# A change to a kernel

A Trainium2 kernel in raw Bass. Each change is traced through the code before it is run; then its result is given, and at the end why.

## The inputs

From the reference program:

~~~python
D_MODEL = 1024
BATCH = 1
SEQ = 512
DEPTH = 1
S5_GROUPS = 16
S5_GROUP_DIM = 16
S5_WIDTH = S5_GROUPS * S5_GROUP_DIM
S5_STATE = 64
S5_DT_MIN = 1e-3
S5_DT_MAX = 1e-1
MLSTM_HEADS = 4
MLSTM_HEAD_DIM = 96
MLSTM_WIDTH = MLSTM_HEADS * MLSTM_HEAD_DIM
MLSTM_CHUNK = 128
CONV_WIDTH = 4
FOX_HEADS = 6
FOX_HEAD_DIM = 64
FOX_WIDTH = FOX_HEADS * FOX_HEAD_DIM
FOX_BLOCK = 128
N_BRANCHES = 3
FFN_HIDDEN = -(-8 * D_MODEL // (3 * 256)) * 256
EPS = 1e-6
IN_SIZES = (S5_WIDTH,
            MLSTM_WIDTH,
            MLSTM_WIDTH,
            MLSTM_WIDTH,
            MLSTM_HEADS,
            MLSTM_HEADS,
            FOX_WIDTH,
            FOX_WIDTH,
            FOX_WIDTH,
            FOX_HEADS,
            N_BRANCHES * D_MODEL)
N_IN = S5_WIDTH + 3 * MLSTM_WIDTH + 2 * MLSTM_HEADS + 3 * FOX_WIDTH + FOX_HEADS + N_BRANCHES * D_MODEL
kernel_name = 'hybrid_s5_mlstm_fox_adaln'
~~~

The reference program's inputs, by name, type and shape:

~~~text
x: float32 [1, 512, 1024]
c: float32 [1, 1024]
mod_w: float32 [1, 1024, 6144]
mod_b: float32 [1, 6144]
norm1_g: float32 [1, 1024]
norm2_g: float32 [1, 1024]
w_in: float32 [1, 1024, 5646]
b_in: float32 [1, 5646]
s5_a_re: float32 [1, 16, 64]
s5_a_im: float32 [1, 16, 64]
s5_log_dt: float32 [1, 16]
s5_b_re: float32 [1, 16, 64, 16]
s5_b_im: float32 [1, 16, 64, 16]
s5_c_re: float32 [1, 16, 16, 64]
s5_c_im: float32 [1, 16, 16, 64]
s5_d: float32 [1, 256]
s5_w_glu: float32 [1, 256, 256]
mlstm_conv_w: float32 [1, 4, 384]
mlstm_conv_b: float32 [1, 384]
mlstm_wq: float32 [1, 4, 96, 96]
mlstm_wk: float32 [1, 4, 96, 96]
mlstm_norm_g: float32 [1, 384]
w_up_s5: float32 [1, 256, 1024]
w_up_mlstm: float32 [1, 384, 1024]
w_up_fox: float32 [1, 384, 1024]
w_out: float32 [1, 1024, 1024]
ffn_w1: float32 [1, 1024, 2816]
ffn_w3: float32 [1, 1024, 2816]
ffn_w2: float32 [1, 2816, 1024]
final_g: float32 [1024]
~~~

## The kernel

This version passes the check below. Parts that the changes do not touch are left out, as marked.

~~~python
import math
from contextlib import ExitStack
import concourse.bass as bass
from concourse import mybir
F32 = mybir.dt.float32
F32R = mybir.dt.float32r
I32 = mybir.dt.int32
ALU = mybir.AluOpType
ACT = mybir.ActivationFunctionType
AX = mybir.AxisListType
P = 128
D = 1024
KB = D // P
L = 512
NT = L // P
# ... lines 16 to 19 left out
NS5 = S5W // GD * NST // P
MH, MD = 4, 96
MW = MH * MD
FH, FD = 6, 64
FW = FH * FD
NEG = -1.0e30
MAGIC = 1.5 * 2.0 ** 23
TWO_PI = 2.0 * math.pi
# ... lines 28 to 33 stand in the diff
OFF_FQ = OFF_MF + MH
OFF_FF = OFF_FQ + 3 * FW
# ... lines 36 to 41 left out
NA = len(A_CHUNKS)
COL0 = {"u": 0, "mqk": OFF_MQK, "mv": OFF_MQK + MW, "mo": OFF_MQK + 2 * MW,
        "fq": OFF_FQ, "fk": OFF_FQ + FW, "fv": OFF_FQ + 2 * FW, "g": OFF_G}
V_N1, V_N2, V_MOD, V_BIN, V_CW, V_CB, V_NG, V_D = 0, 8, 16, 64, 108, 120, 123, 126
VB = {"u": 0, "mqk": 2, "mv": 5, "mo": 8, "fq": 11, "fk": 14, "fv": 17, "g": 20}
S_UP = NA
S_OUT = S_UP + KB
S_F1 = S_OUT + KB
# ... lines 50 to 53 left out
PJ = [0, 512, 896, 1152]
def bcast(ap, n):
    return ap.unsqueeze(2).broadcast_to([ap.shape[0], ap.shape[1], n])
def build(nc, x, c, mod_w, mod_b, norm1_g, norm2_g, w_in, b_in, a_re, a_im, log_dt, b_re, b_im,
# ... lines 58 to 60 left out
    with es:
        base = (nc.sbuf_base + 127) // 128 * 128
        KiB = 1024
        def at(name, shape, dt, kib):
            return nc.alloc_sbuf_tensor_at(name, shape, dt, offset=base + int(kib * KiB))
        def sem(name):
            return es.enter_context(nc.semaphore(name))
        small = [0.0]
        def sm(name, cols, dt=F32, parts=P):
            t = at(name, [parts] + list(cols), dt, small[0])
            size = 4
            for n in cols:
                size *= n
            small[0] += (size + 31) // 32 * 32 / KiB
            return t
        ident = sm("ident", [P])
        negmask = sm("negmask", [P])
        ones = sm("ones", [P])
        vec = sm("vec", [P])
        s5c = sm("s5c", [P])
        modc = sm("modc", [48])
        gs1 = sm("gs1", [KB])
        gs2 = sm("gs2", [KB])
        cf = sm("cf", [KB])
        sp = sm("sp", [26, NS5])
        spi = sm("spi", [NS5], I32)
        th_hi_r = sm("th_hi_r", [NS5], F32R)
        fbias = sm("fbias", [1])
        bq8 = sm("bq8", [3])
        ngh = sm("ngh", [3])
        ssq = sm("ssq", [NT])
        rstd = sm("rstd", [NT])
# ... lines 93 to 98 stand in the diff
        gt = sm("gt", [NT, 36])
        emt = sm("emt", [NT, MH])
        mden = sm("mden", [2, NT])
        mrms = sm("mrms", [NT * MH])
# ... lines 103 to 106 left out
        h_hi = at("h_hi", [P, KB, L], F32R, 7)
        h_lo = at("h_lo", [P, KB, L], F32R, 23)
# ... lines 109 to 115 left out
        tab_c = at("tab_c", [P, NS5, L], F32, 67)
        tab_s = at("tab_s", [P, NS5, L], F32, 83)
# ... lines 118 to 120 left out
        xnT = at("xnT", [P, KB, L], F32, 99)
        hs = at("hs", [P, 2, L], F32, 121)
# ... lines 123 to 129 left out
        X = 131
# ... lines 131 to 134 left out
        tmpa = at("tmpa", [P, 2, L], F32, X + 6.5)
        ctmp = at("ctmp", [P, L], F32, X + 11.5)
        tpos = at("tpos", [P, L], F32, X + 11.5)
# ... lines 138 to 141 left out
        bpad = at("bpad", [P, 2176], F32, X + 21.5)
        pf = at("pf", [P, 2, L], F32, X + 21.5)
        pt = at("pt", [P, 2, L], F32, X + 25.5)
        Z = X + 29.5
# ... lines 146 to 154 left out
        modB = at("modB", [P, 2, KB, 512], F32, Z)
        fcum = at("fcum", [10, L], F32, Z + 36.125)
        rows1 = at("rows1", [P, P], F32, Z + 36.125)
        rows2 = at("rows2", [P, P], F32, Z + 36.625)
# ... lines 159 to 165 stand in the diff
        tmpp = at("tmpp", [P, L], F32, Z + 44.125)
        macc = at("macc", [P, 2, 256], F32, Z + 44.125)
        modrow = at("modrow", [1, 2, 512], F32, Z + 32.125)
        assert Z + 46.125 <= 207.5
# ... lines 170 to 177 left out
        XT = Z + 12.125
        xtok2 = at("xtok2", [P, NT, D], F32, XT)
        xT = at("xT", [P, KB, L], F32, XT + 16)
# ... lines 181 to 184 left out
        htmp = at("htmp", [P, 4, L], F32, 123)
        htm2 = at("htm2", [P, 4, L], F32, 131)
# ... lines 187 to 189 left out
        sil = at("sil", [P, 2, L], F32, 159)
        aa = at("aa", [P, 2, L], F32, 163)
# ... lines 192 to 197 stand in the diff
        assert 171 <= XT
        ps = [es.enter_context(nc.psum_tensor(f"bank{i}", [P, 512], F32)) for i in range(8)]
        s_const = sem("constants_ready")
# ... lines 201 to 213 left out
        dve_step = sem("dve_step")
# ... lines 215 to 218 left out
        s_modd = sem("mod_first_summed_dve")
# ... lines 220 to 225 left out
        s_modmm = sem("mod_piece_multiplied")
# ... lines 227 to 229 left out
        s_modc = sem("mod_columns_ready")
        s_ssq = sem("x_square_sums")
        s_std = sem("std_ready")
        s_xn = sem("x_normalised")
# ... lines 234 to 245 stand in the diff
        s_btc = sem("s5_b_copied")
# ... lines 247 to 260 left out
        s_rt = sem("token_rows_ready")
# ... lines 262 to 272 left out
        s_ms = sem("mlstm_scores")
# ... lines 274 to 284 left out
        s_nft = sem("fox_forget_rows")
# ... lines 286 to 298 left out
        s_x2t = sem("x_retransposed")
# ... lines 300 to 305 left out
        s_sq = sem("squares_ready")
# ... lines 307 to 315 stand in the diff
        s_alo = sem("act_lo_ready")
# ... lines 317 to 323 left out
        def win_cols(kind, i):
            c0 = COL0[kind] + P * i
# ... lines 326 to 342 left out
        assert S_F1 % 4 == 1 and S_F2 % 4 == 1
        (DT, MAG, EM1, ANG, TH, KQ, SN, SH, CM1, PP, QQ, DEN, CR, CI, T1, T2, THP, TLO, POL,
         T3) = range(20)
# ... lines 346 to 357 stand in the diff
            sp_.dma_start(rows2[96:104, :], row_view(c[0], 8)).then_inc(s_rows, 16)
# ... lines 359 to 361 left out
            for src, n, r in ROWS1[5:]:
                sp_.dma_start(rows1[r:r + n, :], src).then_inc(s_rows1, 16)
# ... lines 364 to 398 left out
            for e in range(2 * KB):
# ... lines 400 to 413 left out
                for d in range(12):
# ... lines 415 to 420 left out
                    if d >= 4:
# ... lines 422 to 428 stand in the diff
            with sp_.Fori(0, NF // 2) as i:
                for u in range(4):
                    s = S_F1 + u
# ... lines 432 to 451 left out
        def _(pool):
# ... lines 453 to 461 left out
            nc.gpsimd.iota(tpos[:], pattern=[[1, L]], base=0, channel_multiplier=0,
                           allow_small_or_imprecise_dtypes=True).then_inc(s_const, 1)
            nc.gpsimd.memset(wqk[:], 0.0).then_inc(s_pad, 1)
            T, TS = nc.gpsimd.tensor_tensor, nc.gpsimd.tensor_scalar
# ... lines 466 to 468 left out
            T(w0, w0, bcast(cf[:], 512), ALU.mult).then_inc(s_modp, 1)
# ... lines 470 to 496 stand in the diff
            for i in range(NS5):
                s_, c_ = tab_s[:, i], tab_c[:, i]
                pool.wait_ge(s_buc, i + 1)
                pool.wait_ge(s_tab, 2 * (i + 1))
# ... lines 501 to 507 left out
            for h in range(MH):
                for j in range(NT):
                    pool.wait_ge(s_mp, NT * h + j + 1)
                    dst = pm[:, PJ[j]:PJ[j] + P]
                    nc.gpsimd.affine_select(out=dst, in_=dst, compare_op=ALU.is_ge, fill=0.0, base=0,
                                            pattern=[[1, P]], channel_multiplier=-1).then_inc(s_mk, 1)
            for e in range(2, 18):
# ... lines 515 to 520 left out
                if 0 <= n < KB:
                    pool.wait_ge(s_up, 3 * (n + 1))
                    b = n % 2
                    T(mt[b][:, 0], mt[b][:, 0], mt[b][:, 1], ALU.add).then_inc(s_sum, 1)
                    pool.wait_ge(s_sum, 2 * n + 1)
                    T(mt[b][:, 0], mt[b][:, 0], mt[b][:, 2], ALU.add).then_inc(s_sum, 1)
                n = e - 11
                if n >= 1:
                    pool.wait_ge(s_sq, n + 1)
                    if n == 1:
                        T(sqa[:], sq[:, 0], sq[:, 1], ALU.add).then_inc(s_sqa, 1)
# ... lines 532 to 544 stand in the diff
                T(g2w[:, :, 0:n], g2w[:, :, 0:n], bcast(cf[:], n), ALU.mult).then_inc(s_g2, 1)
                for half in (4, 2, 1):
                    step2 += 1
                    pool.wait_ge(s_g2, step2)
                    dst = g2w[:, 0:half, 0:n] if half > 1 else g2a[:, c0:c0 + n]
# ... lines 550 to 552 left out
                    T(dst, a, b, ALU.add).then_inc(s_g2, 1)
# ... lines 554 to 564 left out
        def _(act):
            steps = [0]
            def link(ins):
                steps[0] += 1
                ins.then_inc(act_step, 1)
                act.wait_ge(act_step, steps[0])
# ... lines 571 to 581 left out
            A(rstd[:], ssq[:], ACT.Sqrt, bias=epst[:, 0:1], scale=1.0 / D).then_inc(s_std, 1)
            act.wait_ge(s_scal, 1)
# ... lines 584 to 596 stand in the diff
                    act.wait_ge(w_mm, s - 2)
                A(whi[:, s % 3], raw[:, s % 4], ACT.Copy).then_inc(w_hi, 1)
            def evac(s):
                kind, i = A_CHUNKS[s]
                src = ps[s % 2]
                act.wait_ge(w_mm, s + 1)
                if kind == "f":
                    act.wait_ge(s_small, 16 * 16)
                    A(fz[:], src[0:36, :], ACT.Identity, bias=fbias[0:36, 0:1]).then_inc(s_evac, 1)
# ... lines 606 to 608 left out
                if kind in ("u", "mqk", "fk"):
                    dst = {"u": y5, "mqk": mqk, "fk": kf}[kind]
# ... lines 611 to 619 left out
                elif kind == "fq":
                    act.wait_ge(s_pad, 4)
                    A(qpad[0:FD, 2 * i, :], src[0:FD, :], ACT.Identity, bias=bq8[0:FD, i:i + 1],
                      scale=FD ** -0.5)
# ... lines 624 to 650 left out
            def fox_exp(n):
# ... lines 652 to 655 left out
                ln = P * (t + 1)
                A(pf[:, n % 2, 0:ln], ps[3 + n % 2][:, 0:ln], ACT.Exp, bias=nmx[:, n % 2:n % 2 + 1],
                  accum_out=rsum[:, n:n + 1]).then_inc(s_fe, 1)
            def fox_hi(t):
                act.wait_ge(s_foc, t + 1)
                A(yf_hi[:, :, t * P:(t + 1) * P], fox[:, :, t * P:(t + 1) * P], ACT.Copy).then_inc(s_yhi, 1)
            def row_copy(n):
                act.wait_ge(s_mrow, n + 1)
                A(modrow[:, n], ps[4 + n][0:1, :], ACT.Copy).then_inc(s_mrowc, 1)
            for k in range(KB):
                act.wait_ge(s_xt, k + 1)
                A(xnT[:, k], ps[k % 4][:], ACT.Copy).then_inc(s_xnc, 1)
            table(0)
# ... lines 669 to 689 stand in the diff
                    A(lf[:], lf[:], ACT.Ln, bias=1.0).then_inc(s_ln, 1)
                if t - 3 in S5_AT:
                    i = S5_AT.index(t - 3)
# ... lines 693 to 695 left out
                    else:
                        act.wait_ge(s_hlo, KB)
# ... lines 698 to 773 left out
                n = t - S_OUT - 3
                if 0 <= n < KB:
                    act.wait_ge(s_col, n + 1)
# ... lines 777 to 787 stand in the diff
            for s in range(S_F1, S_F1 + 2):
# ... lines 789 to 800 stand in the diff
            def silu_pair(i, u):
                n = i * 2 + u
                act.wait_ge(w_mm, n * 2 + (S_F1 + 1))
                A(sil[:, u], ps[2 * u][:], ACT.Silu).then_inc(s_sil, 1)
                act.wait_ge(s_h2, n + (KB + 1))
                A(a_hi[:, bass.ds(n, 1), :].rearrange("p a b -> p (a b)"), aa[:, u], ACT.Copy).then_inc(s_ahi, 1)
# ... lines 807 to 848 left out
        def _(dve):
            V = nc.vector
            steps = [0]
            def link(ins):
                steps[0] += 1
                ins.then_inc(dve_step, 1)
                dve.wait_ge(dve_step, steps[0])
# ... lines 856 to 866 left out
            def c_(n):
                return sp[:, n]
            are, aim, ldt = s5c[:, 0:8], s5c[:, 32:40], s5c[:, 64:72]
            def tt(o, a, b, op):
                link(V.tensor_tensor(o, a, b, op))
            def ts(o, a, s1, s2, op0, op1=None):
                link(V.tensor_scalar(o, a, s1, s2, op0, op1) if op1 is not None
                     else V.tensor_scalar(o, a, s1, None, op0))
            def stt(o, a, s1, b, op0, op1):
                link(V.scalar_tensor_tensor(out=o, in0=a, scalar=s1, in1=b, op0=op0, op1=op1))
# ... lines 877 to 897 left out
            tt(c_(ANG), c_(DT), aim, ALU.mult)
            ts(c_(KQ), c_(ANG), 1.0 / TWO_PI, MAGIC, ALU.mult, ALU.add)
            ts(c_(KQ), c_(KQ), MAGIC, None, ALU.subtract)
            for part in (C1, C2, C3):
# ... lines 902 to 911 stand in the diff
                V.tensor_scalar(xtok[:, t], xtok[:, t], rstd[:, t:t + 1], None, ALU.mult).then_inc(s_xn, 1)
            dve.wait_ge(t_rows, 2)
            V.tensor_copy(vec[:], ps[5][:, 0:P]).then_inc(t_cols, 1)
            dve.wait_ge(t_cols, 2)
            fq0 = V_BIN + VB["fq"]
            V.tensor_scalar(bq8[:], vec[:, fq0:fq0 + 3], FD ** -0.5, None, ALU.mult).then_inc(s_halfb, 1)
            V.tensor_scalar(ngh[:], vec[:, V_NG:V_NG + 3], 0.5, None, ALU.mult).then_inc(s_halfb, 1)
            g0, o0 = V_BIN + VB["g"], V_BIN + VB["mo"]
            V.tensor_scalar(hb[:, 0:24], vec[:, g0:g0 + 24], 0.5, None, ALU.mult).then_inc(s_halfb, 1)
# ... lines 921 to 942 left out
            def spread(t, q, ut, half):
                b0 = (q * NS5 + 4 * ut) * P
# ... lines 945 to 947 left out
            for q in range(2):
                tt(b3[0], bsrc[:, q], cr, ALU.mult)
                tt(b3[1], bsrc[:, 1 - q], ci, ALU.mult)
                for ut in range(2):
                    for half in range(2):
                        rows = slice(64 * half, 64 * half + 64)
                        V.tensor_tensor(spread(bpad, q, ut, half), b3[0][rows, 4 * ut:4 * ut + 4],
# ... lines 955 to 975 stand in the diff
                dve.wait_ge(s_ct, 1)
# ... lines 977 to 989 stand in the diff
            ts(w2m[:, 0], w2m[:, 0], cf[:, 0:1], None, ALU.mult)
            for k in range(1, KB):
# ... lines 992 to 995 left out
                else:
# ... lines 997 to 1003 stand in the diff
                                ALU.subtract).then_inc(w_lo, 1)
            lo(0)
            lo(1)
            dve.wait_ge(s_mod1, 4)
            V.tensor_tensor(modc[:, 0:16], ps[7][:, 0:16], vec[:, V_MOD:V_MOD + 16], ALU.add).then_inc(s_modc, 1)
            dve.wait_ge(s_modc, 1)
            V.scalar_tensor_tensor(out=gs1[:], in0=modc[:, 8:16], scalar=1.0, in1=vec[:, V_N1:V_N1 + 8],
                                   op0=ALU.add, op1=ALU.mult).then_inc(s_modc, 1)
# ... lines 1012 to 1021 stand in the diff
                if i >= 2:
                    dve.wait_ge(s_ymm, i - 1)
                pr, pi = pa[:, i % 2, 0], pa[:, i % 2, 1]
                link(V.tensor_tensor(pr, tab_c[:, i], bu[:, 0], ALU.mult))
# ... lines 1026 to 1042 left out
            def forget_rows():
# ... lines 1044 to 1047 left out
                link(V.tensor_tensor_scan(fcum[:], ones[0:10, 0:1].broadcast_to([10, L]), lf[:], 0.0,
                                          ALU.mult, ALU.add))
                link(V.tensor_copy(rt[0:MH, :], fz[32:36, :]))
                link(V.tensor_tensor(rt[0:MH, :], rt[0:MH, :], fcum[0:MH, :], ALU.subtract))
# ... lines 1052 to 1058 stand in the diff
                    return vec[:, V_CW + 3 * tap + i:V_CW + 3 * tap + i + 1]
                link(V.tensor_scalar(cx[:, i], mqk[:, i], wc(3), vec[:, V_CB + i:V_CB + i + 1],
# ... lines 1061 to 1077 left out
            def m_weight(h):
                for j in range(NT):
                    dve.wait_ge(s_ms, NT * h + j + 1)
                    dve.wait_ge(s_me, NT * h + j + 1)
                    b, c0 = m_bank[j]
# ... lines 1083 to 1109 left out
                                       op0=ALU.add, op1=ALU.mult).then_inc(s_hm, 1)
            def nft_row(t):
# ... lines 1112 to 1119 stand in the diff
                dve.wait_ge(s_fs, n + 1)
                if n >= 2:
# ... lines 1122 to 1125 left out
            def fox_out(t):
                dve.wait_ge(s_fe, FH * (t + 1))
                link(V.reciprocal(rinv[:, FH * t:FH * t + FH], rsum[:, FH * t:FH * t + FH]))
# ... lines 1129 to 1134 stand in the diff
            def fox_out_copy(t):
                dve.wait_ge(s_fot, t + 1)
                V.tensor_copy(fox[:, :, t * P:(t + 1) * P],
                              ps[5][:, 0:FW].rearrange("p (i n) -> p i n", n=P)).then_inc(s_foc, 1)
            def fox_lo(t):
                dve.wait_ge(s_yhi, 5 + t + 1)
                sl = slice(t * P, (t + 1) * P)
                V.tensor_tensor(yf_lo[:, :, sl], fox[:, :, sl], yf_hi[:, :, sl].bitcast(F32),
                                ALU.subtract).then_inc(s_ylo, 1)
            def merge_lo(n):
                dve.wait_ge(s_mhi, n + 1)
                V.scalar_tensor_tensor(out=m_lo[:, n], in0=mt[n % 2][:, 0], scalar=0.5,
                                       in1=m_hi[:, n].bitcast(F32), op0=ALU.mult,
                                       op1=ALU.subtract).then_inc(s_mlo, 1)
            def residual(n, bank, g0):
# ... lines 1150 to 1161 stand in the diff
                    dve.wait_ge(s_rtt, 1)
                    V.tensor_copy(gt[:].rearrange("p t n -> p (t n)"), ps[6][:, 0:NT * 36]).then_inc(s_gt, 1)
# ... lines 1164 to 1174 left out
                if t in (14, 22):
                    ut = (t - 14) // 8
# ... lines 1177 to 1195 left out
                if t == 38:
                    for i in range(2):
                        dve.wait_ge(s_yhi, i + 1)
                        V.scalar_tensor_tensor(out=ys_lo[:, i], in0=y5[:, i], scalar=0.5,
                                               in1=ys_hi[:, i].bitcast(F32), op0=ALU.mult,
                                               op1=ALU.subtract).then_inc(s_ylo, 1)
# ... lines 1202 to 1206 left out
                if t == 42:
                    for i in range(3):
                        dve.wait_ge(s_yhi, 2 + i + 1)
# ... lines 1210 to 1217 stand in the diff
                    fox_max(2 * p + 1)
                if t in (39, 42, 45):
# ... lines 1220 to 1241 left out
                        merge_lo(n)
                if t == S_OUT + 3:
# ... lines 1244 to 1249 stand in the diff
                        dve.wait_ge(s_modc, 3)
                        dve.wait_ge(s_x2c, KB)
                    dve.wait_ge(w_mm, S_OUT + n + 1)
                    residual(n, n % 2, 16)
                for d in range(12):
                    if MOD_AT[d] == t - S_UP - 2:
                        dve.wait_ge(s_mhalf, d + 1)
                        if d >= 2:
                            dve.wait_ge(s_modmm, d - 1)
                        V.tensor_reduce(macc[:, d % 2], modr[MOD_SLOT[d]][:, 0:4].rearrange("p k n -> p n k"),
                                        AX.X, ALU.add).then_inc(s_mred, 1)
            for n in range(S_F1 - 3 - S_OUT, KB):
# ... lines 1262 to 1287 stand in the diff
                dve.wait_ge(s_sil, n + 1)
                dve.wait_ge(w_mm, n * 2 + (S_F1 + 2))
                V.tensor_tensor(aa[:, u], sil[:, u], ps[2 * u + 1][:], ALU.mult).then_inc(s_h2, 1)
                dve.wait_ge(s_h2, n + (KB + 1))
                dve.wait_ge(s_ahi, n + 1)
                V.tensor_tensor(dst(a_lo), aa[:, u], dst(a_hi).bitcast(F32), ALU.subtract).then_inc(s_alo, 1)
# ... lines 1294 to 1336 left out
        def _(pe):
# ... lines 1338 to 1366 left out
            def mod_columns(j, rows):
                for i in range(4):
                    ins = mm(ps[7][:, 4 * j + i:4 * j + i + 1], rows[:, i * P:(i + 1) * P],
                             ones[0:rows.shape[0], 0:1], start=True, stop=True)
                ins.then_inc(s_mod1, 1)
# ... lines 1372 to 1382 stand in the diff
                b_transposes(g)
            pe.wait_ge(s_modp, 4)
# ... lines 1385 to 1399 stand in the diff
            def s5_bu(i):
                if i == 0:
                    pe.wait_ge(s_btc, 4)
                    pe.wait_ge(s_evac, A_CHUNKS.index(("u", 1)) + 1)
# ... lines 1404 to 1406 left out
                mm(ps[4][:], bT[:, 1, i, :], y5[:, i // 4], start=True, stop=True).then_inc(s_bu, 1)
            def s5_y(i):
# ... lines 1409 to 1414 left out
                for q in range(2):
                    b0 = (q * NS5 + i) * P
# ... lines 1417 to 1442 left out
            def m_scores(h):
                if h:
                    pe.wait_ge(s_md, NT * h)
                else:
# ... lines 1447 to 1453 stand in the diff
                for j in range(NT):
                    b, c0 = {0: (3, 0), 1: (4, 0), 3: (4, 384), 2: (7, 0)}[j]
                    mm(ps[b][:, c0:c0 + L - P * j], kr[:, h % 2, j * P:(j + 1) * P], qr[:, h % 2, j * P:L],
                       start=True, stop=True).then_inc(s_ms, 1)
            def m_numerators(h):
# ... lines 1459 to 1462 left out
                for t in range(NT):
                    for j in range(t + 1):
                        c0 = PJ[j] + P * (t - j)
# ... lines 1466 to 1486 left out
            def fox_scores(n):
                t, h = divmod(n, FH)
                ln = P * (t + 1)
                pe.wait_ge(s_nft, t + 1)
                if n >= 2:
                    pe.wait_ge(s_fe, n - 1)
                else:
# ... lines 1494 to 1500 stand in the diff
            def fox_transposes(n, outs):
# ... lines 1502 to 1505 left out
                else:
                    pe.wait_ge(s_mh, MH)
# ... lines 1508 to 1578 left out
            for s in range(NA):
# ... lines 1580 to 1585 stand in the diff
                    ins = split_mm(ps[s % 2][:], whi[:, s % 3, k], wlo[:, s % 4, k], h_hi[:, k], h_lo[:, k],
# ... lines 1587 to 1591 left out
            def late_mod(e):
                for d in range(12):
                    if MOD_AT[d] == e:
                        pe.wait_ge(s_mred, d + 1)
                        for i in range(2):
                            col = 2 * d + i
                            dst = ps[5][:, col:col + 1] if col < 8 else ps[7][:, col - 8:col - 7]
                            ins = mm(dst, macc[:, d % 2, i * P:(i + 1) * P], ones[:, 0:1], start=True, stop=True)
                        ins.then_inc(s_modmm, 1)
            for n in range(KB):
                s = S_UP + n
# ... lines 1603 to 1654 left out
            mm(ps[2][:], ones[:], dg[:].rearrange("p t n -> p (t n)"), start=True, stop=True).then_inc(s_rb, 1)
            with pe.Fori(0, NF // 2) as i:
                for u in range(2):
                    for w in range(2):
                        s = S_F1 + 2 * u + w
                        pe.wait_ge(w_lo, i * 4 + (s + 1))
                        if w == 0:
# ... lines 1662 to 1668 stand in the diff
            pe.wait_ge(s_g2, 12)
            for m in range(KB):
                ins = mm(ps[7][:, 16 + m:17 + m], g2a[:, m * P:(m + 1) * P], ones[:, 0:1], start=True, stop=True)
# ... lines 1672 to 1686 left out
            for g in range(2 * NT):
                half, t = divmod(g, NT)
# ... lines 1689 to 1720 left out
~~~

## The check

Each version is built for the chip and then run in the instruction-level simulator with its race detector on. The run must end, and the outputs must be finite and agree with the reference within bounds. A version can fail by a data race, a semaphore race, a deadlock, NaN or inf, wrong values, a read of memory that it has not written, or a refusal by the build. The simulator fills memory that was never written with NaN and refuses most reads of bytes that still belong to an earlier tile. The race detector takes semaphore waits and drains, with what follows from them, as order. Queue order serves between TensorE's matmuls and transposes, except in the row-tile case below; on another engine it does not order a compute instruction's write after an earlier compute instruction's read, whatever the distance. It also counts as data races, when nothing orders them, two engines on one PSUM bank and 32-partition quadrant, reads included; two matmuls from different row tiles of one tiling mode into one bank and quadrant; and two Pool instructions in which different Q7 cores both read or both write the same 16 partitions, the cores being counted from each operand's start partition. A wait on an engine's compute instruction covers its earlier compute instructions. Most reads of SBUF or PSUM bytes last written under another tensor's name are refused, padding included.

## Change 1, to the kernel above

~~~diff
--- before.py
+++ after.py
@@ -28,6 +28,7 @@
 C1 = 6.28125
 C2 = 0.0019352436065673828
 C3 = TWO_PI - C1 - C2
+TURN = 6.2831850
 OFF_MQK = S5W
 OFF_MI = S5W + 3 * MW
 OFF_MF = OFF_MI + MH
@@ -93,6 +94,7 @@
         epst = sm("epst", [1])
         halfpi = sm("halfpi", [1])
         warm = sm("warm", [1])
+        sel = sm("sel", [10], F32R)
         warm2 = sm("warm2", [1])
         ldt2 = sm("ldt2", [2])
         hb = sm("hb", [27])
@@ -159,7 +161,8 @@
         negm = at("negm", [MH, L], F32, Z + 38.125)
         bsrc = at("bsrc", [P, 2, NS5, GD], F32, Z + 38.125)
         bbar = at("bbar", [P, 2, NS5 * GD], F32, Z + 39.125)
-        nft = at("nft", [10, 2, L], F32, Z + 40.125)
+        nft = at("nft", [42, 2, L], F32R, Z + 40.125)
+        negr = at("negr", [36, L], F32R, Z + 42.125)
         tmpc = at("tmpc", [P, L], F32, Z + 40.125)
         cdup = at("cdup", [P, 2, 2, 2, NST], F32, Z + 42.125)
         fo = at("fo", [P, FW], F32, Z + 44.125)
@@ -192,6 +195,7 @@
         sq2 = at("sq2", [P, 2, L], F32, 159)
         sqa2 = at("sqa2", [P, L], F32, 163)
         gfin = at("gfin", [P, D], F32, 167)
+        x1g = at("x1g", [P, KB, L], F32, XT)
         g2w = at("g2w", [P, KB, 384], F32, XT + 4)
         g2a = at("g2a", [P, D], F32, XT)
         otok = at("otok", [P, NT, D], F32, 71)
@@ -234,12 +238,12 @@
         s_xt = sem("x_transposed")
         s_xnc = sem("x_transposed_copied")
         s_hhi = sem("h_hi_ready")
+        s_hs = sem("h_in_float32")
         s_hlo = sem("h_lo_ready")
         s_evac = sem("w_in_chunk_out")
         s_scal = sem("s5_scalar_inputs")
         s_trig = sem("s5_trig")
         s_ang = sem("s5_angles")
-        s_angp = sem("s5_angle_steps_pool")
         s_tab = sem("s5_tables")
         s_bpad = sem("s5_b_placed")
         s_bt = sem("s5_b_transposed")
@@ -307,9 +311,12 @@
         s_sqa = sem("squares_accumulated")
         s_sqmm = sem("squares_summed")
         s_dg = sem("rstd_diagonal")
+        s_gs2 = sem("scale2_ready")
+        s_x1g = sem("x1_scaled")
         s_rb = sem("rstd_broadcast")
         s_h2 = sem("x1_and_act_products")
-        s_hf = sem("h2_in_float32")
+        s_hf = sem("h2_hi_ready")
+        s_hlop = sem("h2_lo_ready_pool")
         s_halfb = sem("scaled_biases_ready")
         s_sil = sem("silu_ready")
         s_ahi = sem("act_hi_ready")
@@ -346,12 +353,12 @@
         S5_AT = [3 + 2 * i for i in range(NS5)]
         MQK_AT = [18 + 3 * h for h in range(MH)]
         FOX_AT = 31
-        TAB0 = 4
         MOD_AT = (3, 4, 5, 7, 8, 9, 10, 11, 11, 12, 12, 13)
         MOD_SLOT = (0, 1, 2, 3, 4, 5, 2, 6, 7, 8, 3, 4)
-        MOD_BASE = 2 * KB * P
+        MOD_COL = (2048, 2304, 2560, 2816, 4096, 4352, 4608, 4864, 3072, 3328, 3584, 3840)
+        H2_POOL = (2, 5)
+        BT_BANK = (2, 3, 6, 1)
         FBANK = (0, 1, 2, 3, 7, 4, 5, 0)
-        ANG_STEPS = 9
         @block.sync
         def _(sp_):
             sp_.wait_ge(s_zero, 1)
@@ -422,7 +429,7 @@
                         sp_.wait_ge(s_mprod, d - 3)
                     if MOD_SLOT[d] in MOD_SLOT[:d]:
                         sp_.wait_ge(s_mred, MOD_SLOT[:d].index(MOD_SLOT[d]) + 1)
-                    c0 = MOD_BASE + 256 * d
+                    c0 = MOD_COL[d]
                     sp_.dma_start(modr[MOD_SLOT[d]][:], mod_w[:, c0:c0 + 256].rearrange("(k p) n -> p k n", p=P)
                                   ).then_inc(m_loaded[d % 4], 16)
             sp_.dma_start(gfin[:], final_g.rearrange("(a n) -> a n", a=1).broadcast_to([P, D])).then_inc(s_gf, 16)
@@ -470,27 +477,6 @@
             for n, half in enumerate((4, 2, 1)):
                 pool.wait_ge(s_modp, n + 1)
                 T(w0[:, 0:half], w0[:, 0:half], w0[:, half:2 * half], ALU.add).then_inc(s_modp, 1)
-            pool.wait_ge(s_scal, 3)
-            step = 0
-            def then_wait(ins, last=False):
-                nonlocal step
-                step += 1
-                ins.then_inc(s_angp, 1)
-                if not last:
-                    pool.wait_ge(s_angp, step)
-            for i in range(TAB0, NS5):
-                ta, r, u = tab_s[:, i], tab_c[:, i], tmpp[:]
-                then_wait(TS(ta, tpos[:], sp[:, THP, i:i + 1], MAGIC, ALU.mult, ALU.add))
-                TS(r, ta, MAGIC, -C1, ALU.subtract, ALU.mult).then_inc(s_angp, 1)
-                step += 1
-                then_wait(TS(u, tpos[:], th_hi_r[:, i:i + 1].bitcast(F32), None, ALU.mult))
-                then_wait(T(r, r, u, ALU.add))
-                then_wait(TS(u, ta, MAGIC, -(C2 + C3), ALU.subtract, ALU.mult))
-                then_wait(T(r, r, u, ALU.add))
-                then_wait(TS(u, tpos[:], sp[:, TLO, i:i + 1], None, ALU.mult))
-                then_wait(T(r, r, u, ALU.add))
-                then_wait(TS(r, r, -3.1415925, 3.1415925, ALU.max, ALU.min), True)
-            assert step == ANG_STEPS * (NS5 - TAB0)
             pool.wait_ge(s_mod1, 4)
             nc.gpsimd.memset(vm[:, :, :, MD], 1.0).then_inc(s_pad, 1)
             nc.gpsimd.memset(qpad[:], 0.0).then_inc(s_pad, 1)
@@ -532,13 +518,13 @@
                     else:
                         pool.wait_ge(s_sqa, n - 1)
                         T(sqa[:], sqa[:], sq[:, n % 2], ALU.add).then_inc(s_sqa, 1)
-            for k in range(KB):
+            for k in H2_POOL:
                 pool.wait_ge(s_hf, k + 1)
-                T(h_lo[:, k], htm2[:, k % 4], h_hi[:, k].bitcast(F32), ALU.subtract).then_inc(s_hlo, 1)
+                T(h_lo[:, k], htm2[:, k % 4], h_hi[:, k].bitcast(F32), ALU.subtract).then_inc(s_hlop, 1)
             step2 = 0
             for blk, c0 in enumerate(range(0, D, 384)):
                 n = min(384, D - c0)
-                pool.wait_ge(s_x2t, KB)
+                pool.wait_ge(s_h2, KB)
                 pool.dma_start(g2w[:, :, 0:n], mod_w[:, 5 * D + c0:5 * D + c0 + n].rearrange("(k p) n -> p k n", p=P)
                                ).then_inc(s_g2l, 16)
                 pool.wait_ge(s_g2l, 16 * (blk + 1))
@@ -584,13 +570,10 @@
             A(sp[:, SN], sp[:, TH], ACT.Sin).then_inc(s_trig, 1)
             A(sp[:, SH], sp[:, TH], ACT.Sin, scale=0.5).then_inc(s_trig, 1)
             def table(i):
-                if i < TAB0:
-                    act.wait_ge(s_ang, i + 1)
-                else:
-                    act.wait_ge(s_angp, ANG_STEPS * (i - TAB0 + 1))
-                A(tab_s[:, i], tab_c[:, i], ACT.Sin).then_inc(s_tab, 1)
+                act.wait_ge(s_ang, i + 1)
+                A(tab_s[:, i], tab_c[:, i], ACT.Sin, scale=TURN).then_inc(s_tab, 1)
                 link(A(tab_c[:, i], tab_c[:, i], ACT.Abs))
-                A(tab_c[:, i], tab_c[:, i], ACT.Sin, bias=halfpi[:, 0:1], scale=-1.0).then_inc(s_tab, 1)
+                A(tab_c[:, i], tab_c[:, i], ACT.Sin, bias=halfpi[:, 0:1], scale=-TURN).then_inc(s_tab, 1)
             def hi(s):
                 act.wait_ge(w_loaded[s % 4], SLOT_LOADS[s])
                 if s >= 3:
@@ -669,21 +652,25 @@
             row_copy(0)
             hi(0)
             hi(1)
-            table(1)
             row_copy(1)
             act.wait_ge(s_modc, 2)
             for k in range(KB):
-                A(h_hi[:, k], xnT[:, k], ACT.Identity, bias=modc[:, k:k + 1],
-                  scale=gs1[:, k:k + 1]).then_inc(s_hhi, 1)
+                b, g = modc[:, k:k + 1], gs1[:, k:k + 1]
+                if k % 2:
+                    if k >= 3:
+                        act.wait_ge(s_hlo, k - 1)
+                    A(hs[:, 1], xnT[:, k], ACT.Identity, bias=b, scale=g).then_inc(s_hs, 1)
+                A(h_hi[:, k], xnT[:, k], ACT.Identity, bias=b, scale=g).then_inc(s_hhi, 1)
+            hi(2)
             for t in range(1, S_F1):
-                if t >= 2:
+                if t >= 3:
                     hi(t)
                 if 3 <= t < NA + 3:
                     evac(t - 3)
                 if 11 <= t < 17:
                     v_copy(t - 11)
-                if t + 1 < NS5:
-                    table(t + 1)
+                if t < NS5:
+                    table(t)
                 if t == 4:
                     link(A(lf[:], fz[0:10, :], ACT.Abs))
                     link(A(lf[:], lf[:], ACT.Exp, scale=-1.0))
@@ -777,11 +764,18 @@
                     if n >= 2:
                         act.wait_ge(s_sqa, max(1, n - 2))
                     A(sq[:, n % 2], xT[:, n], ACT.Square).then_inc(s_sq, 1)
+            def scaled(n):
+                A(x1g[:, n], xT[:, n], ACT.Copy, scale=gs2[:, n:n + 1]).then_inc(s_x1g, 1)
+            act.wait_ge(s_gs2, 1)
+            act.wait_ge(s_x2t, KB)
+            A(warm[:], epst[:], ACT.Sqrt)
+            for n in range(S_F1 - 3 - S_OUT):
+                scaled(n)
             for n in range(S_F1 - 3 - S_OUT, KB):
                 act.wait_ge(s_col, n + 1)
                 act.wait_ge(s_sqa, n - 2)
                 A(sq[:, n % 2], xT[:, n], ACT.Square).then_inc(s_sq, 1)
-            A(warm[:], epst[:], ACT.Sqrt)
+                scaled(n)
             act.wait_ge(s_sqmm, 1)
             A(rstd[:], ps[6][:, 0:NT], ACT.Sqrt, bias=epst[:, 0:1], scale=1.0 / D).then_inc(s_std, 1)
             act.wait_ge(w_mm, S_F1)
@@ -789,12 +783,11 @@
                 act.wait_ge(w_loaded[s % 4], SLOT_LOADS[s])
                 A(whi4[:, s % 4], raw[:, s % 4], ACT.Copy).then_inc(w_hi, 1)
             for k in range(KB):
-                b, g = modc[:, 24 + k:25 + k], gs2[:, k:k + 1]
+                b = modc[:, 24 + k:25 + k]
                 act.wait_ge(s_h2, k + 1)
-                if k >= 4:
-                    act.wait_ge(s_hlo, KB + k - 3)
-                A(htm2[:, k % 4], htmp[:, k % 4], ACT.Identity, bias=b, scale=g)
-                A(h_hi[:, k], htmp[:, k % 4], ACT.Identity, bias=b, scale=g).then_inc(s_hf, 1)
+                if k in H2_POOL:
+                    A(htm2[:, k % 4], htmp[:, k % 4], ACT.Identity, bias=b)
+                A(h_hi[:, k], htmp[:, k % 4], ACT.Identity, bias=b).then_inc(s_hf, 1)
             for s in range(S_F1 + 2, S_F1 + 4):
                 act.wait_ge(w_loaded[s % 4], SLOT_LOADS[s])
                 A(whi4[:, s % 4], raw[:, s % 4], ACT.Copy).then_inc(w_hi, 1)
@@ -902,10 +895,23 @@
                 stt(c_(ANG), c_(KQ), -part, c_(ANG), ALU.mult, ALU.add)
             V.tensor_scalar(c_(TH), c_(ANG), -3.1415925, 3.1415925, ALU.max, ALU.min).then_inc(s_scal, 1)
             dve.wait_ge(s_scal, 1)
-            link(V.tensor_copy(th_hi_r[:], c_(TH)))
-            th_hi = th_hi_r[:].bitcast(F32)
-            V.tensor_tensor(c_(TLO), c_(TH), th_hi, ALU.subtract).then_inc(s_scal, 1)
-            V.tensor_scalar(c_(THP), c_(TH), 1.0 / TWO_PI, None, ALU.mult).then_inc(s_scal, 1)
+            ts(c_(THP), c_(TH), 1.0 / TWO_PI, None, ALU.mult)
+            link(V.tensor_copy(th_hi_r[:], c_(THP)))
+            f_hi = th_hi_r[:].bitcast(F32)
+            ts(c_(TLO), f_hi, -C1, None, ALU.mult)
+            tt(c_(TLO), c_(TLO), c_(TH), ALU.add)
+            for part in (C2, C3):
+                stt(c_(TLO), f_hi, -part, c_(TLO), ALU.mult, ALU.add)
+            ts(c_(TLO), c_(TLO), 1.0 / TWO_PI, None, ALU.mult)
+            def angles(i):
+                r = tab_c[:, i]
+                ts(r, tpos[:], sp[:, THP, i:i + 1], MAGIC, ALU.mult, ALU.add)
+                ts(r, r, MAGIC, None, ALU.subtract)
+                stt(r, tpos[:], f_hi[:, i:i + 1], r, ALU.mult, ALU.subtract)
+                stt(r, tpos[:], sp[:, TLO, i:i + 1], r, ALU.mult, ALU.add)
+                V.tensor_scalar(r, r, -0.5, 0.5, ALU.max, ALU.min).then_inc(s_ang, 1)
+            dve.wait_ge(s_const, 6)
+            angles(0)
             dve.wait_ge(s_std, 1)
             link(V.reciprocal(rstd[:], rstd[:]))
             for t in range(NT):
@@ -955,21 +961,10 @@
                                         b3[1][rows, 4 * ut:4 * ut + 4],
                                         ALU.add if q else ALU.subtract).then_inc(s_bpad, 1)
                 dve.wait_ge(s_bpad, 4 * (q + 1))
-            def angles(i):
-                ta, tb = tmpa[:, 0], tmpa[:, 1]
-                V.tensor_scalar(ta, tpos[:], sp[:, THP, i:i + 1], MAGIC, ALU.mult, ALU.add).then_inc(dve_step, 1)
-                steps[0] += 1
-                dve.wait_ge(dve_step, steps[0])
-                ts(tb, ta, MAGIC, -C1, ALU.subtract, ALU.mult)
-                stt(tb, tpos[:], th_hi[:, i:i + 1], tb, ALU.mult, ALU.add)
-                ts(tmpc[:], ta, MAGIC, -(C2 + C3), ALU.subtract, ALU.mult)
-                stt(tmpc[:], tpos[:], sp[:, TLO, i:i + 1], tmpc[:], ALU.mult, ALU.add)
-                tt(tb, tb, tmpc[:], ALU.add)
-                V.tensor_scalar(tab_c[:, i], tb, -3.1415925, 3.1415925, ALU.max, ALU.min).then_inc(s_ang, 1)
             def b_copy(g):
                 dve.wait_ge(s_bt, g + 1)
                 V.tensor_copy(bT[:, g // 2, 4 * (g % 2):4 * (g % 2) + 4, :].rearrange("p a b -> p (a b)"),
-                              ps[6][:]).then_inc(s_btc, 1)
+                              ps[BT_BANK[g]][:]).then_inc(s_btc, 1)
             def c_place():
                 dve.wait_ge(s_bt, 4)
                 link(V.memset(cT[:, 0:2048], 0.0))
@@ -977,13 +972,10 @@
                 for q in range(2):
                     for ut in range(2):
                         for half in range(2):
-                            src = ps[6][64 * half:64 * half + 64, (2 * q + ut) * P:(2 * q + ut + 1) * P]
+                            src = ps[4][64 * half:64 * half + 64, (2 * q + ut) * P:(2 * q + ut + 1) * P]
                             src = src.rearrange("p (j n) -> p j n", n=32)[:, :, GD * half:GD * half + GD]
                             V.tensor_scalar(spread(cT, q, ut, half), src, -1.0 if q else 1.0, None,
                                             ALU.mult).then_inc(s_ctc, 1)
-            dve.wait_ge(s_const, 6)
-            dve.wait_ge(s_scal, 3)
-            angles(0)
             w2m = modB[:, 0]
             dve.wait_ge(s_mod0[2], 16)
             dve.wait_ge(s_cf, 1)
@@ -997,7 +989,7 @@
                     ins.then_inc(s_modd, 1)
             for g in range(4):
                 b_copy(g)
-            angles(1)
+            c_place()
             def lo(s):
                 dve.wait_ge(w_hi, s + 1)
                 V.tensor_tensor(wlo[:, s % 4], raw[:, s % 4], whi[:, s % 3].bitcast(F32),
@@ -1012,10 +1004,16 @@
             dve.wait_ge(s_modc, 2)
             dve.wait_ge(s_xnc, KB)
             for k in range(KB):
-                link(V.tensor_scalar(hs[:, k % 2], xnT[:, k], gs1[:, k:k + 1], modc[:, k:k + 1],
-                                     ALU.mult, ALU.add))
+                if k % 2:
+                    dve.wait_ge(s_hs, k // 2 + 1)
+                else:
+                    if k:
+                        dve.wait_ge(s_hlo, k - 1)
+                    link(V.tensor_scalar(hs[:, 0], xnT[:, k], gs1[:, k:k + 1], modc[:, k:k + 1],
+                                         ALU.mult, ALU.add))
                 dve.wait_ge(s_hhi, k + 1)
                 V.tensor_tensor(h_lo[:, k], hs[:, k % 2], h_hi[:, k].bitcast(F32), ALU.subtract).then_inc(s_hlo, 1)
+            lo(2)
             def s5_first(i):
                 dve.wait_ge(s_buc, i + 1)
                 dve.wait_ge(s_tab, 2 * (i + 1))
@@ -1052,7 +1050,13 @@
                 link(V.tensor_tensor_scan(negm[:], rt[0:MH, :], rt[0:MH, :], 0.0, ALU.max, ALU.max))
                 link(V.tensor_tensor(rt[32:36, :], negm[:], fcum[0:MH, :], ALU.add))
                 link(V.tensor_scalar(rt[32:36, :], rt[32:36, :], -1.0, None, ALU.mult))
-                V.tensor_scalar(negm[:], negm[:], -1.0, None, ALU.mult).then_inc(s_rt, 1)
+                link(V.tensor_scalar(negm[:], negm[:], -1.0, None, ALU.mult))
+                link(V.tensor_scalar(negr[:], ones[0:36, 0:1].broadcast_to([36, L]), 0.0, None, ALU.mult))
+                link(V.tensor_copy(negr[0:MH, :], negm[:]))
+                link(V.tensor_tensor(negr[32:36, :], negm[:], negr[0:MH, :].bitcast(F32), ALU.subtract))
+                link(V.tensor_scalar(sel[0:42, :], ones[0:42, 0:1].broadcast_to([42, 10]), 0.0, None, ALU.mult))
+                link(V.tensor_copy(sel[0:10, :], ident[0:10, 0:10]))
+                V.tensor_copy(sel[32:42, :], ident[32:42, 32:42]).then_inc(s_rt, 1)
             def conv(i):
                 dve.wait_ge(s_evac, A_CHUNKS.index(("mqk", i)) + 1)
                 def wc(tap):
@@ -1112,8 +1116,16 @@
                 if t >= 2:
                     dve.wait_ge(s_fs, FH * (t - 1))
                 ln = P * (t + 1)
-                V.tensor_scalar(nft[:, t % 2, 0:ln], fcum[:, 0:ln], fcum[:, P * t:P * t + 1], -1.0,
-                                ALU.subtract, ALU.mult).then_inc(s_nft, 1)
+                if t == 0:
+                    dve.wait_ge(s_ms, NT * MH)
+                    link(V.tensor_scalar(nft[:], ones[0:42, 0:2].unsqueeze(2).broadcast_to([42, 2, L]), 0.0, None,
+                                         ALU.mult))
+                else:
+                    dve.wait_ge(s_nft, t)
+                v, n_hi = tmpp[0:10, 0:ln], nft[0:10, t % 2, 0:ln]
+                link(V.tensor_scalar(v, fcum[:, 0:ln], fcum[:, P * t:P * t + 1], -1.0, ALU.subtract, ALU.mult))
+                link(V.tensor_copy(n_hi, v))
+                V.tensor_tensor(nft[32:42, t % 2, 0:ln], v, n_hi.bitcast(F32), ALU.subtract).then_inc(s_nft, 1)
             def fox_max(n):
                 t, h = divmod(n, FH)
                 b = ps[3 + n % 2]
@@ -1129,6 +1141,8 @@
                 dve.wait_ge(s_fv, FH * (t + 1))
                 if t:
                     dve.wait_ge(s_fot, t)
+                else:
+                    dve.wait_ge(s_nft, NT)
                 V.tensor_tensor(fo[:].rearrange("p (h n) -> p h n", n=FD),
                                 ps[6][:, 0:FW].rearrange("p (h n) -> p h n", n=FD),
                                 bcast(rinv[:, FH * t:FH * t + FH], FD), ALU.mult).then_inc(s_fo, 1)
@@ -1150,12 +1164,10 @@
                 V.scalar_tensor_tensor(out=xT[:, n], in0=ps[bank][:], scalar=modc[:, g0 + n:g0 + n + 1],
                                        in1=xT[:, n], op0=ALU.mult, op1=ALU.add).then_inc(s_col, 1)
             for t in range(1, S_F1):
-                if t >= 2:
+                if t >= 3:
                     lo(t)
-                if t == 1:
-                    c_place()
-                if t in (1, 2):
-                    angles(t + 1)
+                if t < NS5:
+                    angles(t)
                 if t == 5:
                     forget_rows()
                 if t == 8:
@@ -1210,8 +1222,8 @@
                         V.scalar_tensor_tensor(out=ym_lo[:, i], in0=hm[:, i], scalar=ngh[:, i:i + 1],
                                                in1=ym_hi[:, i].bitcast(F32), op0=ALU.mult,
                                                op1=ALU.subtract).then_inc(s_ylo, 1)
-                if t in (30, 33, 36, 39):
-                    nft_row((t - 30) // 3)
+                if t in (32, 34, 36, 39):
+                    nft_row({32: 0, 34: 1, 36: 2, 39: 3}[t])
                 p = t - FOX_AT - 3
                 if 0 <= p < 12:
                     fox_max(2 * p)
@@ -1244,6 +1256,11 @@
                     dve.wait_ge(s_modmm, 4)
                     V.tensor_tensor(modc[:, 16:24], ps[5][:, 0:8], vec[:, V_MOD + 16:V_MOD + 24],
                                     ALU.add).then_inc(s_modc, 1)
+                if t == S_UP + MOD_AT[7] + 3:
+                    dve.wait_ge(s_modmm, 8)
+                    link(V.tensor_tensor(modc[:, 32:40], ps[7][:, 0:8], vec[:, V_MOD + 32:V_MOD + 40], ALU.add))
+                    V.scalar_tensor_tensor(out=gs2[:], in0=modc[:, 32:40], scalar=1.0, in1=vec[:, V_N2:V_N2 + 8],
+                                           op0=ALU.add, op1=ALU.mult).then_inc(s_gs2, 1)
                 n = t - S_OUT - 3
                 if 0 <= n < KB:
                     if n == 0:
@@ -1262,26 +1279,33 @@
                 dve.wait_ge(w_mm, S_OUT + n + 1)
                 residual(n, n % 2, 16)
             dve.wait_ge(s_modmm, 12)
-            V.tensor_tensor(modc[:, 24:40], ps[7][:, 0:16], vec[:, V_MOD + 24:V_MOD + 40],
+            V.tensor_tensor(modc[:, 24:32], ps[7][:, 8:16], vec[:, V_MOD + 24:V_MOD + 32],
                             ALU.add).then_inc(s_modc, 1)
-            dve.wait_ge(s_modc, 4)
-            link(V.scalar_tensor_tensor(out=gs2[:], in0=modc[:, 32:40], scalar=1.0, in1=vec[:, V_N2:V_N2 + 8],
-                                        op0=ALU.add, op1=ALU.mult))
+            def h2_lo(k):
+                dve.wait_ge(s_hf, k + 1)
+                V.scalar_tensor_tensor(out=h_lo[:, k], in0=htmp[:, k % 4], scalar=modc[:, 24 + k:25 + k],
+                                       in1=h_hi[:, k].bitcast(F32), op0=ALU.add, op1=ALU.subtract
+                                       ).then_inc(s_hlo, 1)
             def lo4(s):
                 dve.wait_ge(w_hi, s + 1)
                 V.tensor_tensor(wlo[:, s % 4], raw[:, s % 4], whi4[:, s % 4].bitcast(F32),
                                 ALU.subtract).then_inc(w_lo, 1)
-            lo4(S_F1)
-            lo4(S_F1 + 1)
             dve.wait_ge(s_std, 2)
             link(V.reciprocal(rstd[:], rstd[:]))
             V.tensor_tensor(dg[:], ident[:].unsqueeze(1).broadcast_to([P, NT, P]), bcast(rstd[:], P),
                             ALU.mult).then_inc(s_dg, 1)
+            lo4(S_F1)
             dve.wait_ge(s_rb, 1)
             for k in range(KB):
+                dve.wait_ge(s_x1g, k + 1)
                 if k >= 4:
                     dve.wait_ge(s_hf, k - 3)
-                V.tensor_tensor(htmp[:, k % 4], xT[:, k], ps[2][:], ALU.mult).then_inc(s_h2, 1)
+                    dve.wait_ge(s_hlo, KB + k - 3 - sum(j <= k - 4 for j in H2_POOL))
+                V.tensor_tensor(htmp[:, k % 4], x1g[:, k], ps[2][:], ALU.mult).then_inc(s_h2, 1)
+                if k and k - 1 not in H2_POOL:
+                    h2_lo(k - 1)
+            h2_lo(KB - 1)
+            lo4(S_F1 + 1)
             lo4(S_F1 + 2)
             lo4(S_F1 + 3)
             def act_product(n, u, dst):
@@ -1372,11 +1396,10 @@
             def b_transposes(g):
                 q, ut = divmod(g, 2)
                 pe.wait_ge(s_bpad, 8)
-                if g:
-                    pe.wait_ge(s_btc, g)
+                pe.wait_ge(s_xnc, KB)
                 for j in range(4):
                     b0 = (q * NS5 + 4 * ut + j) * P
-                    ins = tr(ps[6][:, j * P:(j + 1) * P], bpad[:, b0:b0 + P], ident[:])
+                    ins = tr(ps[BT_BANK[g]][:, j * P:(j + 1) * P], bpad[:, b0:b0 + P], ident[:])
                 ins.then_inc(s_bt, 1)
             mod_as_row(0, modA[:, 1], [s_mod0[1]])
             for g in range(4):
@@ -1385,15 +1408,14 @@
             mod_columns(0, modA[:, 0, 0])
             pe.wait_ge(s_mrowc, 1)
             mod_columns(1, modrow[:, 0])
-            pe.wait_ge(s_modd, 1)
-            mod_columns(2, modB[:, 0, 0])
-            pe.wait_ge(s_btc, 4)
             pe.wait_ge(s_s5w, 16 * 6)
             for q in range(2):
                 for ut in range(2):
                     c0 = (2 * q + ut) * P
-                    ins = tr(ps[6][:, c0:c0 + P], cdup[:, q, ut].rearrange("p a b -> p (a b)"), ident[:])
+                    ins = tr(ps[4][:, c0:c0 + P], cdup[:, q, ut].rearrange("p a b -> p (a b)"), ident[:])
             ins.then_inc(s_ct, 1)
+            pe.wait_ge(s_modd, 1)
+            mod_columns(2, modB[:, 0, 0])
             mod_as_row(1, modB[:, 1], s_mod0[3:5])
             pe.wait_ge(s_mrowc, 2)
             mod_columns(3, modrow[:, 1])
@@ -1447,7 +1469,7 @@
                     pe.wait_ge(s_vc, 6)
                     pe.wait_ge(s_ypre, 2)
                     pe.wait_ge(s_buc, NS5)
-                mm(ps[6][:], ident[0:MH, h:h + 1].broadcast_to([MH, P]), negm[:], start=True, stop=True)
+                mm(ps[6][:], sel[0:36, h:h + 1].broadcast_to([36, P]), negr[:], start=True, stop=True)
                 pe.wait_ge(s_mqkc, 2 * (h + 1))
                 if h:
                     pe.wait_ge(s_mp, NT * h)
@@ -1494,7 +1516,7 @@
                     pe.wait_ge(s_mp, NT * MH)
                     pe.wait_ge(s_evac, A_CHUNKS.index(("fk", 2)) + 1)
                 b = ps[3 + n % 2][:, 0:ln]
-                mm(b, ident[0:10, MH + h:MH + h + 1].broadcast_to([10, P]), nft[:, t % 2, 0:ln],
+                mm(b, sel[0:42, MH + h:MH + h + 1].broadcast_to([42, P]), nft[:, t % 2, 0:ln],
                    start=True, stop=False)
                 mm(b, qpad[:, h, t * P:(t + 1) * P], kf[:, h // 2, 0:ln], start=False,
                    stop=True).then_inc(s_fs, 1)
@@ -1580,6 +1602,8 @@
                 pe.wait_ge(w_lo, s + 1)
                 if s >= 2:
                     pe.wait_ge(s_evac, s - 1)
+                elif s == 1:
+                    pe.wait_ge(s_btc, 4)
                 for k in range(KB):
                     if s == 0:
                         pe.wait_ge(s_hlo, k + 1)
@@ -1662,7 +1686,10 @@
                             pe.wait_ge(s_h2, i * 2 + (KB - 1 + u))
                         for k in range(KB):
                             if u == 0 and w == 0:
-                                pe.wait_ge(s_hlo, KB + k + 1)
+                                if k in H2_POOL:
+                                    pe.wait_ge(s_hlop, H2_POOL.index(k) + 1)
+                                else:
+                                    pe.wait_ge(s_hlo, KB + k + 1 - sum(j < k for j in H2_POOL))
                             ins = split_mm(ps[2 * u + w][:], whi4[:, s % 4, k], wlo[:, s % 4, k], h_hi[:, k],
                                            h_lo[:, k], k == 0, k == KB - 1)
                         ins.then_inc(w_mm, 1)
~~~

### Trace

1. The hunks, in order.
- `TURN`; `sel` [128,10] F32R; `nft` becomes [42,2,512] F32R at Z+40.125; `negr` [36,512] F32R at Z+42.125; `x1g` at XT.
- Semaphores: `s_hs`, `s_gs2`, `s_x1g`, `s_hlop` added, `s_angp` removed.
- `MOD_COL`, `H2_POOL = (2, 5)`, `BT_BANK = (2, 3, 6, 1)`; the mod load column.
- Pool: angle block removed; `h_lo` only for k = 2, 5; `g2w` load waits on `s_h2`.
- ScalarE: `table` scales; `hs[:, 1]` for odd k; `hi(2)` earlier; `scaled`; h2 loop.
- VectorE: `angles` in place in `tab_c`, run early; `b_copy` banks; `c_place` from `ps[4]`, earlier; `hs` loop; `negr`, `sel`; `nft_row` through `tmpp`; `fox_out` wait; schedule; `gs2`; `modc[:, 24:32]`; `h2_lo`.
- TensorE: B transposes into four banks; C transposes into `ps[4]`; `sel` matmuls; wait on `s_btc`; split `h_lo` waits.

2. B transposes into banks 2, 3, 6, 1. ScalarE reads `ps[k % 4]` for `xnT`; `pe.wait_ge(s_xnc, KB)` covers those reads. Chunk s = 1 writes `ps[1]` after `s_btc` 4. Chunk 0 uses `ps[0]`, outside the set.

3. C transposes into `ps[4]`. `row_copy(0)` reads `ps[4]`; `pe.wait_ge(s_mrowc, 1)` precedes the transposes. `c_place` waits `s_ct` 1 and now precedes `lo(0)`. The next printed writer, `s5_bu`, follows chunk 0, which waits `w_lo` 1, raised by VectorE after `c_place`. Does the earlier `c_place` form a cycle? `s_ct` needs `s_bpad` 8, `s_xnc`, `s_modp` 4, `s_mrowc` 1, and no longer `s_modd` or `s_btc`; `s_bpad` is raised before `c_place`. No cycle.

4. First h loop. For odd k ScalarE writes `hs[:, 1]`; at k = 3 it waits `s_hlo` 2, the k = 1 reader; at k = 7 `s_hlo` 6, the k = 5 reader. VectorE waits `s_hs` 1 at k = 1, 4 at k = 7. For even k = 2 it waits `s_hlo` 1 (the k = 0 read of `hs[:, 0]`); k = 6 waits 5 (k = 4). Each slot is guarded by its previous reader.

5. `angles`. Every step is linked; the last raises `s_ang`, which `table(i)` awaits at i + 1. `tpos` is covered by `s_const` 6. `s_scal` now stops at 1, and the remaining printed waits ask for 1. `tpos` shares X+11.5 with `ctmp`; the last read is `angles(7)` at t = 7, and the `ctmp` users are left out. The removed Pool block carried only `s_scal` 3 and `s_angp`. Values: r = t·f − round(t·f) in turns, clamped to ±0.5, times 6.2831850 stays within ±π.

6. `negr` over `cdup` (both Z+42.125). TensorE read `cdup` before `s_ct`, which VectorE awaited in `c_place`; `forget_rows` at t = 5 is later. `sel` rows 32..35, columns 0..3 hold `ident[32:36, 32:36]`, so column h picks `negr[h]` + `negr[32 + h]`; column 4 + h picks `nft` rows 4 + h and 36 + h. Rows 10..31 of both operands are zeroed. `negr[32:36]` has both inputs at partition 0 and its output at 32, as the existing `rt[32:36]` line does with `negm` and `fcum`. The PE wait on `s_rt` before `m_scores` is left out; its count is unchanged at one increment, which now covers `sel` and `negr`.

7. `nft` spans 4 KiB from Z+40.125; slot 1 overlaps `negr`. `dve.wait_ge(s_ms, NT * MH)` = 16 is the last score matmul of h = 3, after the `negr` matmul in TensorE order, so the zero fill follows all reads. Does moving to t = 32 form a cycle? `MQK_AT` ends at 27; the PE schedule is left out. `v` sits in `tmpp`, sharing bytes with `fo`. `dve.wait_ge(s_nft, t)` orders rewrites of `v`. `nft_row(3)` and `fox_out(0)` appear both at t = 39, `nft_row` first, and `fox_out(0)` waits `s_nft` 4 before writing `fo`. The WAR is closed there.

8. Mod columns. d = 0..3 give columns 2048.. → `ps[5][:, 0:8]` → `modc[16:24]`. d = 4..7 give 4096.. → `ps[7][:, 0:8]` → `modc[32:40]`; d = 8..11 give 3072.. → `ps[7][:, 8:16]` → `modc[24:32]`. The mapping agrees.

9. The new read of `ps[7][:, 0:8]`. It runs at VectorE step t = S_UP + 11 + 3 = S_UP + 14, after `s_modmm` 8. TensorE writes d = 8 into `ps[7][:, 8:10]`, the same bank and all quadrants, after `pe.wait_ge(s_mred, 9)`. When is `s_mred` 9 raised? `MOD_AT[7]` = `MOD_AT[8]` = 11, and the reduce runs when `MOD_AT[d] == t - S_UP - 2`, so d = 7 and d = 8 are both reduced at t = S_UP + 13, one step before the read. `late_mod(11)` then issues d = 7 (`s_modmm` 8) and straight after it d = 8, whose only wait is already met or about to be.

10. Does anything order the read against the d = 8 matmuls? The read waits `s_modmm` 8 only. The reduce of d = 8 waits `s_modmm` 7. Between that reduce and the read VectorE runs `lo(S_UP + 14)`. `lo(s)` waits `w_hi` s + 1, and `hi(s)` waits `w_mm` s − 2 = S_UP + 12, that is chunk S_UP + 11 complete. The call site of `late_mod` is left out. With e = 11 tied to chunk S_UP + 11, `late_mod(11)` needs a reduce made at VectorE step S_UP + 13, after `lo(S_UP + 13)`. If it stood before chunk S_UP + 11 raised `w_mm`: `hi(S_UP + 13)` needs only `w_mm` S_UP + 11, so that placement is possible without a cycle, and `lo(S_UP + 14)` would then cover d = 8 through TensorE order. If it stands after the increment, nothing covers it. The residual of this step comes after the read in program text; at t = S_UP + 13, n = t − S_OUT − 3 = 2 waits `w_mm` S_OUT + 3 = S_UP + 11, too early.

11. Step 10 leaves the wait itself as evidence. In the other direction, d = 9 and 10 are reduced at t = S_UP + 14 after the linked read, so their matmuls are ordered. For d = 8 no printed line orders the pair: the read would need `s_modmm` 9. The Trainium skill, "PSUM — Partial Sum Buffer", states that two engines on one bank and quadrant collide even at disjoint columns, and the check counts this as a race.

12. Tail. `scaled` waits `s_gs2` 1 and `s_x2t` KB before writing `x1g` over `xtok2`; `xT[:, n]` was awaited through `s_col`. The Pool `g2w` load waits `s_h2` 8, after the last `x1g` read. `htmp` reuse: k = 4 waits `s_hlo` 9 (k = 0); k = 5, 10; k = 6, 10, with `s_hf` 3 covering ScalarE; k = 7, 11 (k = 3). PE at k = 3 waits 8 + 4 − 1 = 11; k = 7 waits 14 = 8 + 6. `modc[24:32]` raises `s_modc` with no VectorE wait, but later links on VectorE cover it, and ScalarE follows through `s_h2`. `htm2` slots 2 and 1 are each written once.

13. Weighing. Counts, banks and aliases close except step 9–11: the VectorE read of `ps[7][:, 0:8]` against TensorE's d = 8 write into bank 7, unordered by any printed line, with a possible cover through the unprinted `late_mod` placement. Build refusal over float32r operands and a cycle at `nft_row(0)` rank lower. The forecast is a PSUM bank data race.

Verdict before the run: it fails with a data race (chance of passing: 36 in 100).

### Result

The version failed with a data race.

~~~text
PsumBankConflict: PSUM bank conflict (core 0): DVE READ(bank7) and the earlier PE WRITE(bank7) both use PSUM bank 7, partitions 0-31, and nothing orders them: the earlier instruction is PE instruction #1840 and engine DVE is only synchronized with PE instructions through #1838.
Prior Instruction I-5470 :  PE Matmult out=[dt.float32@bank7_set+9:[[512, 128], [1, 1]]] in=[dt.float32@ones_51_set:[[128, 128], [1, 1]], dt.float32@macc_139_set+128:[[512, 128], [1, 128]]] start_tensor_calc=True stop_tensor_calc=True tile_size=(128, 128) tile_position=(0, 0)  update:S[mod_piece_multiplied]++1
Current Instruction I-2973 : DVE TensorTensor wait:S[mod_piece_multiplied]>=8 out=[dt.float32@modc_54_set+32:[[48, 128], [1, 8]]] in=[dt.float32@bank7_set:[[512, 128], [1, 8]], dt.float32@vec_52_set+48:[[128, 128], [1, 8]]] op=AluOpType.add  update:S[dve_step]++1
~~~

## Trying a fix

Steps 9 to 11 found this: PE #1840 is the d = 8, i = 1 matmul into bank7 column 9, while DVE's wait for 8 reaches only #1838, d = 7. The repair tried here is to wait for 9; later writes follow reductes issued after the linked read.

~~~diff
--- before.py
+++ after.py
@@ -1258,5 +1258,5 @@
                                     ALU.add).then_inc(s_modc, 1)
                 if t == S_UP + MOD_AT[7] + 3:
-                    dve.wait_ge(s_modmm, 8)
+                    dve.wait_ge(s_modmm, 9)
                     link(V.tensor_tensor(modc[:, 32:40], ps[7][:, 0:8], vec[:, V_MOD + 32:V_MOD + 40], ALU.add))
                     V.scalar_tensor_tensor(out=gs2[:], in0=modc[:, 32:40], scalar=1.0, in1=vec[:, V_N2:V_N2 + 8],
~~~

A count of 9 puts both d = 8 matmuls before the read. Their reduction is made at t = S_UP + 13, one step earlier, so the wait closes no cycle. The matmuls of d = 9 to 11 need reductions that VectorE makes after the linked read. The printed tail counts, s_hlo up to 14 and s_hlop up to 2, agree. What remains is a fault in the tail that this race hid. Chance of passing: 86 in 100.

The patched version passed the check.

The run confirms that a count of 9 closes the race and adds no deadlock; the patched version was not run on a chip. It is a cure: both d = 8 matmuls now end before VectorE reads bank 7. It holds the read until d = 8 has been multiplied, and gives up nothing of the change. The bank choice in `late_mod` is another place to mend.

## Why change 1 failed

The check requires an order between two engines on one PSUM bank and quadrant, whatever the columns. Before the change the `late_mod` columns of bank 7 were read once, after `s_modmm` 12, when all the mod pieces had been multiplied.

A chip is exposed too: the Trainium skill, "PSUM — Partial Sum Buffer", reports a collision error and wrong reads when two engines overlap on one bank and quadrant, disjoint columns included.

The trace in hindsight. Step 9 found the pair and step 11 named the missing count, 9; both hold. Step 10 rested on the left-out call site of `late_mod` and allowed a cover through `lo(S_UP + 14)`; the message settles that no such cover exists. Steps 5, 6 and 7 leaned on left-out lines (the `ctmp` users, the `s_rt` wait, the TensorE schedule). The patched version keeps those parts of the change and passes, which settles the lesser doubts of step 13 for the check: the float32r operands build, and `nft_row(0)` forms no cycle.

To carry over. When a read of part of a PSUM bank is moved earlier with a lower semaphore count, list the matmuls that still write that bank, in a quadrant that the read touches, after that count, whatever their columns, and check that each is ordered against the read or sent to another bank or quadrant.
